# A change to a kernel

A Trainium2 kernel in raw Bass. Each change is traced through the code before it is run; then its result is given, and at the end why.

## The inputs

From the reference program:

~~~python
D_MODEL = 1024
BATCH = 1
SEQ = 256
DEPTH = 2
HEAD_DIM = 64
FOX_HEADS = 8
SB_HEADS = 8
DIFF_HEADS = 4
DIFF_VDIM = 2 * HEAD_DIM
FOX_WIDTH = FOX_HEADS * HEAD_DIM
SB_WIDTH = SB_HEADS * HEAD_DIM
DIFF_QK_WIDTH = DIFF_HEADS * 2 * HEAD_DIM
DIFF_V_WIDTH = DIFF_HEADS * DIFF_VDIM
BRANCH_WIDTH = 512
N_BRANCHES = 3
Q_BLOCK = 128
FFN_DIM = 3584
N_EXPERTS = 8
TOP_K = 2
RMS_EPS = 1e-6
ALIBI_MAX_BIAS = 8.0
N_DENSE = (DEPTH + 1) // 2
N_MOE = DEPTH // 2
SPLIT_SIZES = (FOX_WIDTH, FOX_WIDTH, FOX_WIDTH, FOX_HEADS,
               SB_WIDTH, SB_WIDTH, SB_WIDTH,
               DIFF_QK_WIDTH, DIFF_QK_WIDTH, DIFF_V_WIDTH,
               N_BRANCHES * D_MODEL)
IN_DIM = sum(SPLIT_SIZES)
kernel_name = 'hybrid_fox_stickbreak_diffattn_moe_block'
_drawn_inputs = setup_inputs
def setup_inputs(seed: int = 0) -> dict:
    key = jax.random.key(seed)
    ks = jax.random.split(key, 20)
    f32 = jnp.float32
    def nrm(k, shape, s):
        return jax.random.normal(k, shape, f32) * s
    return {
        'x': nrm(ks[0], (BATCH, SEQ, D_MODEL), 1.0),
        'c': nrm(ks[1], (BATCH, D_MODEL), 1.0),
        'w_ada': nrm(ks[2], (DEPTH, 2, D_MODEL, 3 * D_MODEL), D_MODEL ** -0.5),
        'b_ada': nrm(ks[3], (DEPTH, 2, 3 * D_MODEL), 0.01),
        'norm_g': 1.0 + nrm(ks[4], (DEPTH, 4, D_MODEL), 0.02),
        'w_in': nrm(ks[5], (DEPTH, D_MODEL, IN_DIM), D_MODEL ** -0.5),
        'fox_f_bias': 2.0 + nrm(ks[6], (DEPTH, FOX_HEADS), 0.5),
        'diff_lambda': nrm(ks[7], (DEPTH, 4, HEAD_DIM), 0.1),
        'diff_subln_g': 1.0 + nrm(ks[8], (DEPTH, DIFF_VDIM), 0.02),
        'w_branch': nrm(ks[9], (DEPTH, N_BRANCHES, BRANCH_WIDTH, D_MODEL), BRANCH_WIDTH ** -0.5),
        'w_out': nrm(ks[10], (DEPTH, D_MODEL, D_MODEL), D_MODEL ** -0.5),
        'ffn_w_gate': nrm(ks[11], (N_DENSE, D_MODEL, FFN_DIM), D_MODEL ** -0.5),
        'ffn_w_up': nrm(ks[12], (N_DENSE, D_MODEL, FFN_DIM), D_MODEL ** -0.5),
        'ffn_w_down': nrm(ks[13], (N_DENSE, FFN_DIM, D_MODEL), FFN_DIM ** -0.5),
        'moe_router': nrm(ks[14], (N_MOE, D_MODEL, N_EXPERTS), D_MODEL ** -0.5),
        'moe_w_gate': nrm(ks[15], (N_MOE, N_EXPERTS, D_MODEL, FFN_DIM), D_MODEL ** -0.5),
        'moe_w_up': nrm(ks[16], (N_MOE, N_EXPERTS, D_MODEL, FFN_DIM), D_MODEL ** -0.5),
        'moe_w_down': nrm(ks[17], (N_MOE, N_EXPERTS, FFN_DIM, D_MODEL), FFN_DIM ** -0.5),
    }
def setup_inputs(seed=0):
    import zlib
    import numpy as np
    out = dict(_drawn_inputs(seed))
    spreads = {}
    factors = {}
    for name, (base, spread) in spreads.items():
        noise = np.random.default_rng([zlib.crc32(name.encode()), seed]).standard_normal(out[name].shape)
        drawn = base * np.exp(spread * noise) if base else spread * noise
        out[name] = __import__('jax').numpy.asarray(drawn.astype(out[name].dtype))
    for name, factor in factors.items():
        out[name] = (out[name] * factor).astype(out[name].dtype)
    return out
~~~

## The kernel

This version passes the check below. Parts that the changes do not touch are left out, as marked.

~~~python
import math
from contextlib import ExitStack
import concourse.bass as bass
from concourse import mybir
F32 = mybir.dt.float32
F32R = mybir.dt.float32r
I32 = mybir.dt.int32
ACT = mybir.ActivationFunctionType
ALU = mybir.AluOpType
AX = mybir.AxisListType
P = 128
D = 1024
SEQ = 256
TILES = SEQ // P
KC = D // P
HEAD = 64
NE = 8
FFN = 3584
NB = 512
UC = 2
FB = FFN // NB
HALF = D // NB
FOX, SB, DIFF = range(3)
EPS = 1e-6
MASKED = -float(2 ** 100)
FAR = -1e38
RAW = 6
SPLIT = 4
AHEAD = SPLIT - 1
ADA = 2
MIX_UNITS = 80
STEP_UNITS = 12
PASS_UNITS = STEP_UNITS * FB
MAX_OVER = 3
COLS = 1 + NE + MAX_OVER + 1
W_OFF = {}
_at = 0
for _name, _w in (("q0", 512), ("k0", 512), ("v0", 512), ("ff", 8), ("q1", 512), ("k1", 512),
                  ("v1", 512), ("q2", 512), ("k2", 512), ("v2", 512), ("gl", 3 * D)):
    W_OFF[_name] = _at
    _at += _w
# ... lines 42 to 49 stand in the diff
    UNITS += [(_j, c, c == 0, c + UC == _k) for c in range(0, _k, UC)]
for _lo in (0, 4):
    for _c in range(HALF):
        UNITS += [(len(JOBS) - 2 + _c, c, c == 0, c + UC == KC) for c in (_lo, _lo + UC)]
assert len(UNITS) == MIX_UNITS
JOB_END = {u[0]: i for i, u in enumerate(UNITS)}
HEADS = [(FOX, h) for h in range(8)] + [(SB, h) for h in range(8)] + [(DIFF, h) for h in range(4)]
SCORE_AT = [13, 14, 16, 17, 19, 20, 22, 23] + [26, 27, 29, 30, 32, 33, 35, 36] + [39, 42, 45, 48]
def mixer_events():
    ev = [(0, "ff"), (1, "logf"), (2, "lam"), (3, "cum"), (4, "cumT"), (4, "lam2")]
    for n in range(3):
        e = 12 * n
        ev += [(e + 3, "evac", 3 * n), (e + 7, "evac", 3 * n + 1), (e + 11, "evac", 3 * n + 2)]
        ev += [(e + 5, "qkT", n, 0, 0), (e + 6, "qkT", n, 0, 1), (e + 9, "qkT", n, 1, 0), (e + 10, "qkT", n, 1, 1)]
    for k, at in enumerate(SCORE_AT):
        late = HEADS[k][0] == DIFF
        ev += [(at, "scores", k), (at + 1, "exp", k), (at + 3 + late, "probsT", k), (at + 5 + late, "values", k)]
        if late:
            ev.append((at + 2, "combine", k))
    ev += [(29, "oT", 0, 0), (30, "oT", 0, 1), (44, "oT", 1, 0), (45, "oT", 1, 1)]
# ... lines 70 to 78 stand in the diff
T_AT = {key: i for i, key in enumerate(T_USES)}
NT = len(T_USES)
NH = len(HEADS)
ADA_MIX = {0: [(0, 2), (1, 0), (1, 1), (1, 2)], 1: [(2, 2), (3, 0), (3, 1), (3, 2)]}
MIX_PIECES = 4 * KC
FFN_PIECES = 2 * KC
PIECE_AT = [2 + 2 * i for i in range(MIX_PIECES)]
PIECE_LEAD = AHEAD + 2
def region(s, part):
    return part if part < 2 else 2 + s % 2
def build(nc, x, c, w_ada, b_ada, norm_g, w_in, fox_f_bias, diff_lambda, diff_subln_g, w_branch,
          w_out, ffn_w_gate, ffn_w_up, ffn_w_down, moe_router, moe_w_gate, moe_w_up, moe_w_down, out):
    lam_init = [0.8 - 0.6 * math.exp(-0.3 * layer) for layer in range(2)]
    ctx = ExitStack()
    with ctx:
        def sb(name, shape, dt=F32, into=ctx):
            return into.enter_context(nc.sbuf_tensor(name, shape, dt))
        def sem(name):
            return ctx.enter_context(nc.semaphore(name))
        xs = sb("xs", [P, TILES, D])
        h = sb("h", [P, TILES, D])
        hT_hi = sb("hT_hi", [P, KC, SEQ], F32R)
        hT_lo = sb("hT_lo", [P, KC, SEQ], F32R)
        raw = sb("raw", [P, RAW, UC, NB])
        w_hi = sb("w_hi", [P, SPLIT, UC, NB], F32R)
        w_lo = sb("w_lo", [P, SPLIT, UC, NB], F32R)
        ada_piece = sb("ada_piece", [P, ADA, D])
        ada_sum = sb("ada_sum", [P, 4, D])
        ada_bias = sb("ada_bias", [P, D])
        mod_scale = sb("mod_scale", [P, D])
# ... lines 109 to 126 left out
        qkT = sb("qkT", [P, 2, 2, 4, SEQ], into=mix)
        staged = sb("staged", [P, TILES, NB], into=mix)
        oT_hi = sb("oT_hi", [P, 4, SEQ], F32R, into=mix)
        oT_lo = sb("oT_lo", [P, 4, SEQ], F32R, into=mix)
        o_rows = sb("o_rows", [P, 2, TILES, NB], into=mix)
        probs = sb("probs", [P, 2, 3 * P], into=mix)
        probsT = sb("probsT", [P, 2, 3 * P], into=mix)
# ... lines 134 to 187 left out
        ps = ctx.enter_context(nc.psum_tensor("ps", [P, 8, NB], F32))
# ... lines 189 to 191 left out
        hi_ready, lo_ready, unit_used = sem("hi_ready"), sem("lo_ready"), sem("unit_used")
# ... lines 193 to 203 left out
        job_read, merged_ready = sem("job_read"), sem("merged_ready")
# ... lines 205 to 210 left out
        t_filled, t_half, t_read = sem("t_filled"), sem("t_half"), sem("t_read")
# ... lines 212 to 233 left out
        MIX_AT = [0, MIX_UNITS + PASS_UNITS]
# ... lines 235 to 240 left out
            const, step, pas = u
            return step * STEP_UNITS + pas * PASS_UNITS + const
        def landings(u):
            const, step, pas = u
            return step * (16 * STEP_UNITS // RAW) + pas * (16 * PASS_UNITS // RAW) + 16 * (const // RAW + 1)
        def chunks(w):
            return w.rearrange("(c p) n -> p c n", p=P)
        def unit_source(layer, i):
            j, c0, _, _ = UNITS[i]
            kind, n, col = JOBS[j]
            if kind == "br":
                w, at = w_branch[layer, n], NB * col
            elif kind == "out":
                w, at = w_out[layer], NB * col
            elif kind == "gl":
                w, at = w_in[layer], W_OFF["gl"] + n * D + NB * col
            else:
                w, at = w_in[layer], W_OFF[f"{kind}{n}"]
            return chunks(w)[:, c0:c0 + UC, at:at + NB]
        def pair(j):
            return (j % 2) * 2 if j < len(JOBS) - 2 else 2 * JOBS[j][2]
        def half_rows(tile, n0=0):
            return tile.rearrange("p (a n) -> p a n", a=HALF)
        def y_banks(t):
            return ps[:, 0:4, :].rearrange("p (c t) n -> p t c n", t=TILES)[:, t]
        def by_chunk(tile):
            return tile.rearrange("p (a c) k -> p a (c k)", a=HALF)
        def by_tile(hT, c0=0, nc_=KC):
            return hT[:, c0:c0 + nc_, :].rearrange("p c (t k) -> p t c k", t=TILES)
        def ada_rows(s):
            return w_ada[s // 2, s % 2].rearrange("(p k) n -> k p n", k=KC)
# ... lines 272 to 280 stand in the diff
            def load_unit(u, src):
                if not (isinstance(u[1], int) and isinstance(u[2], int) and place(u) < RAW):
                    sp.wait_ge(lo_ready, place(u) - RAW + 1)
                sp.dma_start(raw[:, u[0] % RAW], src).then_inc(raw_landed[u[0] % RAW], 16)
            def load_piece(p, s, part, c0):
                if not (isinstance(p[1], int) and p[0] + p[1] < ADA):
                    sp.wait_ge(ada_used, p[1] + (p[0] - ADA + 1))
                w = ada_rows(s)
                row = w[c0] if isinstance(c0, int) else w[bass.ds(c0, 1)].rearrange("o p n -> p (o n)")
                sp.dma_start(ada_piece[:, p[0] % ADA], row[:, part * D:(part + 1) * D]
                             ).then_inc(ada_landed[p[0] % ADA], 16)
            def load_bias(k, s, part):
                if k:
                    sp.wait_ge(bias_used, k)
                sp.dma_start(ada_bias[0:1, :], b_ada[s // 2, s % 2:s % 2 + 1, part * D:(part + 1) * D]
                             ).then_inc(bias_landed, 16)
            def load_g(s):
                sp.wait_ge(scale_ready, s + 1)
                if s < 3:
                    sp.dma_start(g_pre[:], rows_of_g((s + 1) // 2, 2 * ((s + 1) % 2))).then_inc(gpre_landed, 16)
                if s:
                    sp.wait_ge(gate_ready, s)
                sp.dma_start(g_post[:], rows_of_g(s // 2, 2 * (s % 2) + 1)).then_inc(gpost_landed, 16)
            def mixer(layer):
                p = 0
                for i in range(MIX_UNITS):
                    if i == RAW:
                        if layer:
                            sp.wait_ge(unit_used, MIX_AT[1])
                        else:
                            sp.wait_ge(start_used, 2 * KC)
# ... lines 312 to 327 left out
                    load_unit((MIX_AT[layer] + i, 0, 0), unit_source(layer, i))
# ... lines 329 to 371 left out
            sp.wait_ge(unit_used, FFN_AT[1])
# ... lines 373 to 389 left out
        def _(pool):
# ... lines 391 to 396 left out
            own(nc.gpsimd.affine_select(out=ident[:], in_=ident[:], compare_op=ALU.not_equal, fill=1.0,
                                        base=0, pattern=[[-1, P]], channel_multiplier=1))
            own(nc.gpsimd.affine_select(out=tri[:], in_=ones[:], compare_op=ALU.is_ge, fill=0.0,
                                        base=0, pattern=[[1, P]], channel_multiplier=-1))
            nc.gpsimd.affine_select(out=tri_strict[:], in_=ones[:], compare_op=ALU.is_gt, fill=0.0,
                                    base=0, pattern=[[1, P]], channel_multiplier=-1).then_inc(consts_ready, 1)
            for layer in range(2):
                if layer:
                    pool.wait_ge(unit_used, MIX_AT[1])
# ... lines 406 to 410 left out
                own(nc.gpsimd.affine_select(out=pick[:, 0:1], in_=pick[:, 0:1], compare_op=ALU.is_ge, fill=0.0,
                                            base=7, pattern=[[0, 1]], channel_multiplier=-1))
                own(nc.gpsimd.affine_select(out=pick[:, 1:2], in_=pick[:, 1:2], compare_op=ALU.is_ge, fill=0.0,
                                            base=-8, pattern=[[0, 1]], channel_multiplier=1))
                own(nc.gpsimd.affine_select(out=pick[:, 1:2], in_=pick[:, 1:2], compare_op=ALU.is_ge, fill=0.0,
                                            base=15, pattern=[[0, 1]], channel_multiplier=-1))
                for m, op in enumerate((ALU.is_ge, ALU.is_gt)):
                    own(nc.gpsimd.affine_select(out=maskf[:, m * P:(m + 1) * P], in_=zeros[:, 0:P], compare_op=op,
                                                fill=MASKED, base=0, pattern=[[-1, P]], channel_multiplier=1))
                for b in range(TILES):
                    at = distf[:, b * P:(2 * b + 1) * P]
                    own(nc.gpsimd.iota(at, pattern=[[1, (b + 1) * P]], base=-b * P, channel_multiplier=-1,
                                       allow_small_or_imprecise_dtypes=True))
                    own(nc.gpsimd.affine_select(out=at, in_=at, compare_op=ALU.is_ge, fill=MASKED, base=b * P,
# ... lines 425 to 433 left out
            pool.wait_ge(unit_used, FFN_AT[1])
# ... lines 435 to 437 left out
            own(nc.gpsimd.iota(slots[:], pattern=[[1, P]], base=0, channel_multiplier=0,
                               allow_small_or_imprecise_dtypes=True))
            own(nc.gpsimd.iota(rank[:], pattern=[[0, TILES], [-1, NE]], base=NE, channel_multiplier=0,
                               allow_small_or_imprecise_dtypes=True))
            nc.gpsimd.iota(index[:], pattern=[[1, NE]], base=0, channel_multiplier=0,
                           allow_small_or_imprecise_dtypes=True).then_inc(moeconst_ready, 1)
        @block.tensor
        def _(pe):
            mm = nc.tensor.matmul
            def unit(u, banks, stationary, c0, opens, closes):
                s = u[0] % SPLIT
                pe.wait_ge(lo_ready, place(u) + 1)
                for t, bank in enumerate(banks):
                    for k in range(UC):
                        hi, lo = stationary(t, c0 + k)
                        mm(bank, hi, w_hi[:, s, k], start=opens and k == 0, stop=False)
                        mm(bank, hi, w_lo[:, s, k], start=False, stop=False)
                        last = mm(bank, lo, w_hi[:, s, k], start=False, stop=closes and k == UC - 1)
                return last.then_inc(unit_used, 1)
            def of(hi, lo):
                return lambda t, c: (hi[:, c, t * P:(t + 1) * P], lo[:, c, t * P:(t + 1) * P])
# ... lines 459 to 462 left out
            def close(s):
# ... lines 464 to 466 left out
                elif s == 1:
# ... lines 468 to 488 left out
            def mixer(layer):
# ... lines 490 to 493 left out
                def event(e):
                    what, key = e[1], e[1:]
                    if what == "ff":
                        take_t(key)
                        pe.wait_ge(wff_ready, layer + 1)
                        for t in range(TILES):
                            for k in range(KC):
                                hi, lo = of(hT_hi, hT_lo)(t, k)
                                o = psT[:, 8 * t:8 * t + 8]
                                mm(o, hi, wff_hi[:, k], start=k == 0, stop=False)
                                mm(o, hi, wff_lo[:, k], start=False, stop=False)
                                last = mm(o, lo, wff_hi[:, k], start=False, stop=k == KC - 1)
                        last.then_inc(t_filled, 1)
                    elif what == "cum":
# ... lines 508 to 512 left out
                    elif what == "cumT":
# ... lines 514 to 518 left out
                    elif what == "qkT":
                        _, _, n, qk, t = e
                        take_t(key)
                        pe.wait_ge(job_read, job_reads(layer, 3 * n + qk))
# ... lines 523 to 526 left out
                    elif what == "scores":
                        scores(e[2])
                    elif what == "probsT":
# ... lines 530 to 540 left out
                    elif what == "values":
                        values(e[2])
                    elif what == "oT":
# ... lines 544 to 553 left out
                    elif what == "mergedT":
                        half = e[2]
                        pe.wait_ge(merged_ready, 6 * layer + 5 + half)
                        if half == 0:
# ... lines 558 to 561 left out
                        for t in range(TILES):
                            for k in range(4):
                                last = nc.tensor.transpose(
                                    ps[:, 4 + 2 * half + t, k * P:(k + 1) * P],
                                    h[:, t, half * NB + k * P:half * NB + (k + 1) * P], ident[:])
                        last.then_inc(mT_filled, 1)
                def scores(k):
# ... lines 569 to 577 left out
                    if k in (0, 8, 16):
                        pe.wait_ge(t_read, uses0 + T_AT[("qkT", branch, 1, 1)] + 1)
# ... lines 580 to 582 left out
                    for m in range(maps):
                        bank = ps[:, 4 + (m if branch == DIFF else k % 2)]
                        for b in range(TILES):
# ... lines 586 to 592 left out
                            elif branch == SB:
                                mm(diag, ident_r[:], mask_r[:, 1], start=True, stop=False, skip_group_check=True)
                            else:
                                mm(o, slope_r[:, hd], dist_r[:, b * P:b * P + keys], start=True, stop=False,
                                   skip_group_check=True)
                            half = m if branch == DIFF else hd % 2
                            chunk = hd if branch == DIFF else hd // 2
                            rows = slice(half * HEAD, (half + 1) * HEAD)
                            last = mm(o, qkT[rows, n, 0, chunk, b * P:(b + 1) * P], qkT[rows, n, 1, chunk, 0:keys],
                                      start=False, stop=True, skip_group_check=True)
                    last.then_inc(scores_done, 1)
                def values(k):
                    branch, hd = HEADS[k]
                    n = branch % 2
                    pe.wait_ge(t_read, uses0 + T_AT[("probsT", k)] + 1)
                    if k:
                        pe.wait_ge(o_ready, heads0 + k)
                    if branch == FOX and k == 0:
                        pe.wait_ge(job_read, job_reads(layer, 2))
                    if branch == SB and k == 8:
                        pe.wait_ge(job_read, job_reads(layer, 5))
                    if branch == DIFF and k == 16:
                        pe.wait_ge(job_read, job_reads(layer, 8))
                    width, at = (P, (k % 2) * 2 * P) if branch == DIFF else (HEAD, (k % 4) * P)
                    for b in range(TILES):
                        o = psO[:, at + b * width:at + (b + 1) * width]
                        for s in range(b + 1):
                            last = mm(o, probsT[:, k % 2, (b + s) * P:(b + s + 1) * P],
                                      values_in[:, n, s, hd * width:(hd + 1) * width], start=s == 0, stop=s == b)
                    last.then_inc(values_done, 1)
                ev = list(EVENTS)
# ... lines 624 to 630 stand in the diff
                            else:
                                pe.wait_ge(job_read, job_reads(layer, before))
                        if kind == "br":
                            pe.wait_ge(t_read, uses0 + T_AT[("oT", n, 1)] + 1)
                    if kind == "out" and opens:
                        pe.wait_ge(mT_ready, 2 * layer + 1)
                    if kind == "out" and c0 == 4:
                        pe.wait_ge(mT_ready, 2 * layer + 2)
                    if kind == "br" or (kind == "out" and c0 < 4):
                        sta, first = of(oT_hi, oT_lo), c0
                    elif kind == "out":
                        sta, first = of(hT_hi, hT_lo), c0 - 4
                    else:
                        sta, first = of(hT_hi, hT_lo), c0
                    b0 = pair(j)
                    unit((MIX_AT[layer] + i, 0, 0), [ps[:, b0], ps[:, b0 + 1]], sta, first, opens, closes)
                    while ev and ev[0][0] == i:
                        event(ev.pop(0))
            def ffn(u0, pas, g0, dense):
                tiles = range(TILES if dense else 1)
                gates = [ps[:, 4 + t] for t in tiles]
                ups = [ps[:, 6 + t] for t in tiles] if dense else [ps[:, 5]]
                downs = [[ps[:, 2 * c + t] for t in tiles] for c in range(HALF)] if dense else \
                    [[ps[:, c]] for c in range(HALF)]
                sta = of(hT_hi, hT_lo) if dense else of(xg_hi, xg_lo)
                act_sta = of(aT_hi, aT_lo)
                def steps(f):
                    return pas * FB + (g0 + 0) + f
                def wide(at, step, banks):
                    for k in range(4):
                        unit((u0 + at + k, step, pas), banks, sta, UC * k, k == 0, k == 3)
                def down(at, step, closes=False):
                    for c in range(HALF):
                        for k in range(2):
                            last = unit((u0 + at + 2 * c + k, step, pas), downs[c], act_sta, UC * k, False,
                                        closes and k == 1)
                    return last
                def turn(f):
                    pe.wait_ge(act_done, steps(f) + 1)
                    for t in tiles:
                        for k in range(4):
                            last = nc.tensor.transpose(ups[t][:, k * P:(k + 1) * P], act_s[:, t, k * P:(k + 1) * P],
                                                       ident[:])
                    last.then_inc(aT_filled, 1)
                wide(0, 0, gates)
                if not (isinstance(pas, int) and pas == 0 and g0 == 0):
                    pe.wait_ge(aT_ready, steps(0))
                wide(4, 0, ups)
                if not dense:
# ... lines 680 to 689 left out
                with pe.Fori(1, FB) as f:
                    wide(8, f - 1, gates)
# ... lines 692 to 727 left out
            for t in range(TILES):
                o = ps[:, 0, t * NE:(t + 1) * NE]
                for k in range(KC):
                    hi, lo = of(hT_hi, hT_lo)(t, k)
                    mm(o, hi, wr_hi[:, k], start=k == 0, stop=False)
                    mm(o, hi, wr_lo[:, k], start=False, stop=False)
                    last = mm(o, lo, wr_hi[:, k], start=False, stop=k == KC - 1)
# ... lines 735 to 756 left out
        def _(act):
            own = Own(act, act_own)
            go = nc.scalar.activation
            def split(u):
                const, step, pas = u
                act.wait_ge(raw_landed[const % RAW], landings(u))
                if not (isinstance(step, int) and isinstance(pas, int) and place(u) < SPLIT):
                    act.wait_ge(unit_used, place(u) - SPLIT + 1)
# ... lines 765 to 772 left out
            def rstd(col, n, width, src, junk):
                own(go(junk, src, ACT.Square, accum_out=stat[:, col:col + 1]))
                own(go(stat[:, col + 4:col + 5], stat[:, col:col + 1], ACT.Ln, bias=eps_col[:, 0:1], scale=1.0 / width))
                go(stat[:, col + 8:col + 9], stat[:, col + 4:col + 5], ACT.Exp, scale=-0.5).then_inc(rstd_ready, 1)
# ... lines 777 to 782 left out
            def norm(s):
                act.wait_ge(sums_bcast, 1 + 3 * s)
                go(half_rows(mod_shift), ps[:, 4:6], ACT.Copy).then_inc(shift_ready, 1)
                for t in range(TILES):
                    if s:
                        act.wait_ge(x_ready, 2 * (s - 1) + t + 1)
                    elif t == 0:
                        act.wait_ge(x_landed, 16)
                    rstd(2 + t, 0, D, xs[:, t], h[:, t])
                for t in range(TILES):
                    act.wait_ge(hT_filled, 2 * s + t + 1)
                    go(by_tile(hT_hi)[:, t], ps[:, 4 + 2 * t:6 + 2 * t].rearrange("p a (c k) -> p (a c) k", k=P),
                       ACT.Copy).then_inc(hT_half, 1)
            def mixer(layer):
                heads0, uses0 = NH * layer, NT * layer
                base = MIX_AT[layer]
                def job_wait(j):
                    act.wait_ge(unit_used, base + JOB_END[j] + 1)
                def event(e):
                    what = e[1]
                    if what == "logf":
# ... lines 804 to 807 left out
                    elif what == "lam":
                        act.wait_ge(lam_a, layer + 1)
                        go(lam[:, 2:4], lam[:, 0:2], ACT.Exp).then_inc(lam_b, 1)
                    elif what == "cumT":
                        act.wait_ge(t_filled, uses0 + T_AT[e[1:]] + 1)
                        go(cumT[:], psT[:, 0:SEQ], ACT.Copy).then_inc(t_read, 1)
                    elif what == "evac":
                        j = e[2]
                        kind, n, _ = JOBS[j]
                        job_wait(j)
                        src = ps[:, pair(j):pair(j) + 2]
                        if kind == "v":
                            go(values_in[:, n % 2], src, ACT.Copy).then_inc(job_read, 1)
                        else:
                            go(staged[:], src, ACT.Copy, scale=HEAD ** -0.5 if kind == "q" else 1.0
                               ).then_inc(job_read, 1)
                    elif what == "qkT":
                        _, _, n, qk, t = e
                        act.wait_ge(t_filled, uses0 + T_AT[e[1:]] + 1)
                        go(qkT[:, n % 2, qk, :, t * P:(t + 1) * P], psT.rearrange("p (c k) -> p c k", k=P),
                           ACT.Copy).then_inc(t_read, 1)
                    elif what == "scores" and HEADS[e[2]][0] == SB:
# ... lines 830 to 836 left out
                    elif what == "exp":
                        k = e[2]
                        branch = HEADS[k][0]
                        before = k - 1 if branch == DIFF else k - 2
                        if before >= 0:
                            act.wait_ge(t_filled, uses0 + T_AT[("probsT", before)] + 1)
                        if branch == SB:
                            act.wait_ge(loga_ready, 8 * layer + k - 7)
                            go(probs[:, k % 2], soft[:, k % 2], ACT.Exp).then_inc(exp_done, 1)
                            return
                        act.wait_ge(max_ready, 12 * layer + (k + 1 if branch == FOX else k - 7))
                        for m in range(2 if branch == DIFF else 1):
                            bank, buf = (4 + m, m) if branch == DIFF else (4 + k % 2, k % 2)
                            for b in range(TILES):
                                at = slice(b * P, b * P + (b + 1) * P)
                                col = 2 * m + b
                                last = go(probs[:, buf, at], ps[:, bank, at], ACT.Exp,
                                          bias=hstat[:, k % 4, col:col + 1],
                                          accum_out=hstat[:, k % 4, 4 + col:5 + col])
                        last.then_inc(exp_done, 1)
                    elif what == "probsT":
                        k = e[2]
                        act.wait_ge(t_filled, uses0 + T_AT[e[1:]] + 1)
                        go(probsT[:, k % 2], psT[:, 0:3 * P], ACT.Copy).then_inc(t_read, 1)
                    elif what == "oT":
                        _, _, n, t = e
                        act.wait_ge(t_filled, uses0 + T_AT[e[1:]] + 1)
                        go(by_tile(oT_hi, 0, 4)[:, t], psT.rearrange("p (c k) -> p c k", k=P), ACT.Copy
                           ).then_inc(t_half, 1)
                    elif what == "diffscale":
# ... lines 867 to 875 stand in the diff
                        go(staged[:], ps[:, pair(j):pair(j) + 2], ACT.Sigmoid).then_inc(job_read, 1)
                    elif what == "mergedT":
                        half = e[2]
                        act.wait_ge(mT_filled, 2 * layer + half + 1)
                        dst = by_tile(hT_hi, 0, 4) if half else by_tile(oT_hi, 0, 4)
                        for t in range(TILES):
                            last = go(dst[:, t], ps[:, 4 + 2 * half + t].rearrange("p (c k) -> p c k", k=P), ACT.Copy)
                        last.then_inc(mT_half, 1)
                act.wait_ge(small_landed, 64 * (layer + 1))
                go(wff_hi[:], wff[:], ACT.Copy).then_inc(wff_half, 1)
                act.wait_ge(mixconst_ready, layer + 1)
                for b in range(4):
                    go(slope_r[:, b], ident[:], ACT.Copy, scale=2.0 ** (-2 * (b + 1)))
                go(dist_r[:], distf[:], ACT.Copy)
                go(mask_r[:], maskf.rearrange("p (m k) -> p m k", m=2), ACT.Copy).then_inc(mask_ready, 1)
                limit = base + MIX_UNITS + (AHEAD if layer == 0 else 0)
                for e in EVENTS:
                    split_to(min(base + e[0] + 1 + AHEAD, limit))
                    event(e)
                split_to(limit)
            def ffn(u0, pas, g0, dense):
                n = TILES if dense else 1
                gates = ps[:, 4:4 + n]
                ups = ps[:, 6:8] if dense else ps[:, 5:6]
                def steps(f):
                    return pas * FB + g0 + f
                def silu(f, at, step):
                    act.wait_ge(unit_used, place((u0 + at, step, pas)))
                    if not (isinstance(f, int) and dense):
                        act.wait_ge(act_done, steps(f))
                    go(gate_s[:, 0:n], gates, ACT.Silu).then_inc(silu_done, 1)
                def turned(f):
                    act.wait_ge(aT_filled, steps(f) + 1)
                    for t in range(n):
                        last = go(by_tile(aT_hi, 0, 4)[:, t], ups[:, t].rearrange("p (c k) -> p c k", k=P), ACT.Copy)
                    last.then_inc(aT_half, 1)
                def splits(at, step, k):
                    for i in range(k):
                        split((u0 + at + i, step, pas))
                if not dense:
                    splits(0, 0, AHEAD)
                    act.wait_ge(unit_used, place((u0, 0, pas)))
# ... lines 918 to 942 left out
            act.wait_ge(unit_used, MIX_UNITS)
# ... lines 944 to 947 left out
            split_to(MIX_AT[1] + AHEAD)
            use_exp_ln()
            act.wait_ge(unit_used, MIX_AT[1])
# ... lines 951 to 954 left out
            act.wait_ge(unit_used, FFN_AT[1])
# ... lines 956 to 971 left out
            act.wait_ge(unit_used, passes * PASS_UNITS + FFN_AT[1])
# ... lines 973 to 976 left out
        def _(dve):
            own = Own(dve, dve_own)
            tt, ts, stt = nc.vector.tensor_tensor, nc.vector.tensor_scalar, nc.vector.scalar_tensor_tensor
            copy = nc.vector.tensor_copy
            reduce = nc.vector.tensor_reduce
            def split(u):
                dve.wait_ge(hi_ready, place(u) + 1)
                tt(w_lo[:, u[0] % SPLIT], raw[:, u[0] % RAW], w_hi[:, u[0] % SPLIT].bitcast(F32), ALU.subtract
# ... lines 985 to 990 left out
            def piece(p, s, part, c0, bias=None):
# ... lines 992 to 998 left out
                col = c_silu[:, c0:c0 + 1] if isinstance(c0, int) else c_cur[:, 0:1]
                ins = stt(total, w, col, total if bias is None else ada_bias[:], ALU.mult, ALU.add)
# ... lines 1001 to 1004 left out
            def close(s):
                dve.wait_ge(sums_bcast, 3 + 3 * s)
                dve.wait_ge(gpost_landed, 16 * (s + 1))
                tt(half_rows(mod_gate), ps[:, 6:8], half_rows(g_post), ALU.mult).then_inc(gate_ready, 1)
                dve.wait_ge(gate_ready, s + 1)
                dve.wait_ge(rstd_ready, 4 + 4 * s)
                for t in range(TILES):
                    y = y_banks(t) if s < 3 else half_rows(y_acc[:, t])
                    own(stt(half_rows(h[:, t]), y, stat[:, 8 + t:9 + t], half_rows(mod_gate), ALU.mult, ALU.mult))
                    tt(xs[:, t], xs[:, t], h[:, t], ALU.add).then_inc(x_ready, 1)
            def norm(s):
# ... lines 1016 to 1020 left out
                for t in range(TILES):
                    dve.wait_ge(rstd_ready, 4 * s + t + 1)
                    own(stt(h[:, t], xs[:, t], stat[:, 10 + t:11 + t], mod_scale[:], ALU.mult, ALU.mult))
                    tt(h[:, t], h[:, t], mod_shift[:], ALU.add).then_inc(h_ready, 1)
                for t in range(TILES):
                    dve.wait_ge(hT_half, 2 * s + t + 1)
                    tt(by_tile(hT_lo)[:, t], ps[:, 4 + 2 * t:6 + 2 * t].rearrange("p a (c k) -> p (a c) k", k=P),
                       by_tile(hT_hi)[:, t].bitcast(F32), ALU.subtract).then_inc(hT_ready, 1)
            def mixer(layer):
                heads0, uses0 = NH * layer, NT * layer
                base = MIX_AT[layer]
                def event(e):
                    what = e[1]
                    if what == "ff":
                        dve.wait_ge(t_filled, uses0 + T_AT[e[1:]] + 1)
                        tt(fgate[:, 0], psT[:, 0:16].rearrange("p (t n) -> p t n", t=TILES),
# ... lines 1037 to 1039 left out
                    elif what == "lam":
                        own(tt(tail[:, 0:P].rearrange("p (a n) -> p a n", a=2), dl[:, 0::2], dl[:, 1::2], ALU.mult))
# ... lines 1042 to 1045 left out
                        stt(fgate[:, 3], fgate[:, 0], 0.0, fgate[:, 2], ALU.min, ALU.subtract).then_inc(logf_ready, 1)
                    elif what == "cum":
# ... lines 1048 to 1053 left out
                    elif what == "lam2":
                        dve.wait_ge(lam_b, layer + 1)
                        own(tt(lam[:, 4:5], lam[:, 3:4], lam[:, 2:3], ALU.subtract))
                        own(ts(lam[:, 5:6], lam[:, 4:5], -lam_init[layer], None, ALU.add))
                        own(ts(subln[:], subln[:], 1.0 - lam_init[layer], None, ALU.mult))
                    elif what == "scores":
                        k = e[2]
                        branch = HEADS[k][0]
                        if branch == SB:
# ... lines 1063 to 1070 left out
                            tt(soft[:, k % 2], z, tail[:], ALU.subtract).then_inc(loga_ready, 1)
# ... lines 1072 to 1080 left out
                    elif what == "combine":
# ... lines 1082 to 1094 left out
                        last.then_inc(comb_done, 1)
                    elif what == "values":
                        k = e[2]
                        branch, hd = HEADS[k]
                        width, at = (P, (k % 2) * 2 * P) if branch == DIFF else (HEAD, (k % 4) * P)
                        src = psO[:, at:at + 2 * width].rearrange("p (t n) -> p t n", t=TILES)
                        dst = o_rows[:, branch % 2, :, hd * width:(hd + 1) * width]
                        if branch == FOX:
                            s = hstat[:, k % 4]
                            dve.wait_ge(exp_done, heads0 + k + 1)
                            own(nc.vector.reciprocal(s[:, 8:10], s[:, 4:6]))
                            dve.wait_ge(values_done, heads0 + k + 1)
                            tt(dst, src, s[:, 8:10].unsqueeze(2).to_broadcast([P, TILES, HEAD]), ALU.mult
                               ).then_inc(o_ready, 1)
                        else:
                            dve.wait_ge(values_done, heads0 + k + 1)
                            copy(dst, src).then_inc(o_ready, 1)
                    elif what == "diffnorm":
                        dve.wait_ge(o_ready, heads0 + NH)
                        own(tt(values_in[:, 1], o_rows[:, 0], o_rows[:, 0], ALU.mult))
                        reduce(dstat[:, 0], values_in[:, 1].rearrange("p t (n k) -> p (t n) k", k=P), AX.X, ALU.add
                               ).then_inc(dsum_ready, 1)
                    elif what == "diffscale":
                        dve.wait_ge(drstd_ready, layer + 1)
                        o = o_rows[:, 0].rearrange("p t (n k) -> p (t n) k", k=P)
                        own(tt(o, o, dstat[:, 1].unsqueeze(2).to_broadcast([P, 8, P]), ALU.mult))
                        tt(o, o, subln[:].unsqueeze(1).to_broadcast([P, 8, P]), ALU.mult).then_inc(dscaled, 1)
                    elif what == "oT":
                        _, _, n, t = e
                        dve.wait_ge(t_half, 6 * layer + 2 * n + t + 1)
                        tt(by_tile(oT_lo, 0, 4)[:, t], psT.rearrange("p (c k) -> p c k", k=P),
# ... lines 1126 to 1133 stand in the diff
                            tt(dst, br, staged[:], ALU.mult).then_inc(merged_ready, 1)
                        else:
                            own(tt(staged[:], br, staged[:], ALU.mult))
                            tt(dst, dst, staged[:], ALU.add).then_inc(merged_ready, 1)
                    elif what == "mergedT":
                        half = e[2]
                        dve.wait_ge(mT_half, 2 * layer + half + 1)
                        hi, lo = (hT_hi, hT_lo) if half else (oT_hi, oT_lo)
                        for t in range(TILES):
                            last = tt(by_tile(lo, 0, 4)[:, t], ps[:, 4 + 2 * half + t].rearrange("p (c k) -> p c k", k=P),
                                      by_tile(hi, 0, 4)[:, t].bitcast(F32), ALU.subtract)
                        last.then_inc(mT_ready, 1)
                dve.wait_ge(wff_half, layer + 1)
                tt(wff_lo[:], wff[:], wff_hi[:].bitcast(F32), ALU.subtract).then_inc(wff_ready, 1)
                limit = base + MIX_UNITS + (AHEAD if layer == 0 else 0)
                p = 0
                for i in range(MIX_UNITS):
                    split_to(min(base + i + 1 + AHEAD, limit))
                    for e in EVENTS:
                        if e[0] == i:
                            event(e)
                    while p < MIX_PIECES and PIECE_AT[p] <= i:
                        s, part = ADA_MIX[layer][p // KC]
                        piece((PIECE0[2 * layer] + p, 0), s, part, p % KC,
                              BIAS0[2 * layer] + p // KC if p % KC == 0 else None)
                        p += 1
            def ffn(u0, pas, g0, dense):
                n = TILES if dense else 1
                ups = ps[:, 6:8] if dense else ps[:, 5:6]
                def steps(f):
                    return pas * FB + g0 + f
                def splits(at, step, k):
                    for i in range(k):
                        split((u0 + at + i, step, pas))
                def product(f, at, step):
                    dve.wait_ge(silu_done, steps(f) + 1)
                    dve.wait_ge(unit_used, place((u0 + at, step, pas)))
                    tt(act_s[:, 0:n], gate_s[:, 0:n], ups, ALU.mult).then_inc(act_done, 1)
                def turned(f):
                    dve.wait_ge(aT_half, steps(f) + 1)
                    for t in range(n):
                        last = tt(by_tile(aT_lo, 0, 4)[:, t], ups[:, t].rearrange("p (c k) -> p c k", k=P),
                                  by_tile(aT_hi, 0, 4)[:, t].bitcast(F32), ALU.subtract)
                    last.then_inc(aT_ready, 1)
# ... lines 1178 to 1208 left out
            def gathered_low():
                tt(by_chunk(xg_lo), ps[:, 6:8], by_chunk(xg_hi).bitcast(F32), ALU.subtract).then_inc(xg_ready, 1)
            def gather_sum(pas):
# ... lines 1212 to 1214 left out
                for t in range(TILES):
                    dve.wait_ge(scattered, pas * 2 + t + 1)
                    dst = half_rows(y_acc[:, t])
                    stt(dst, ps[:, 2 + 4 * t:4 + 4 * t], cur_w[:, t:t + 1], dst, ALU.mult, ALU.add).then_inc(summed, 1)
# ... lines 1219 to 1227 left out
            def routing():
                bc = lambda col: col.unsqueeze(2).to_broadcast([P, TILES, NE])
                own(copy(rt[:, 0], ps[:, 0, 0:2 * NE].rearrange("p (t e) -> p t e", t=TILES)))
                for a in range(2):
                    logits, equal, first, hot = rt[:, 5 * a], rt[:, 5 * a + 1], rt[:, 5 * a + 2], rt[:, 5 * a + 3]
                    own(reduce(rs[:, 2 * a], logits, AX.X, ALU.max))
                    own(tt(equal, logits, bc(rs[:, 2 * a]), ALU.is_equal))
                    own(tt(first, equal, rank[:], ALU.mult))
                    own(reduce(rs[:, 2 * a + 1], first, AX.X, ALU.max))
                    own(tt(hot, first, bc(rs[:, 2 * a + 1]), ALU.is_equal))
                    if a == 0:
                        own(stt(rt[:, 5], hot, FAR, logits, ALU.mult, ALU.add))
                tt(rs[:, 4], rs[:, 2], rs[:, 0], ALU.subtract).then_inc(wdiff_ready, 1)
                tt(route[:, 1], rt[:, 3], rt[:, 8], ALU.add).then_inc(sel_ready, 1)
# ... lines 1242 to 1244 left out
                own(tt(rs[:, 8], rs[:, 5], rs[:, 7], ALU.mult))
                tt(rt[:, 4], rt[:, 3], bc(rs[:, 7]), ALU.mult)
                own(tt(rt[:, 9], rt[:, 8], bc(rs[:, 8]), ALU.mult))
                tt(route[:, 2], rt[:, 4], rt[:, 9], ALU.add)
# ... lines 1249 to 1256 left out
                for j in range(MAX_OVER):
                    own(stt(rt[:, 12 + j, 0], rt[:, 11, 0], float(j + 1), rt[:, 10, 0], ALU.is_equal, ALU.mult))
                    own(tt(rt[:, 12 + j, 1], rt[:, 12 + j, 0], index[:], ALU.mult))
                    own(reduce(expert_f[:, j:j + 1], rt[:, 12 + j, 1], AX.X, ALU.add))
                    own(tt(rt[:, 16:19].rearrange("p q t e -> p (q t) e"), flat,
# ... lines 1262 to 1287 left out
            split_to(MIX_AT[1] + AHEAD)
# ... lines 1289 to 1294 left out
            tt(wr_lo[:], wr[:], wr_hi[:].bitcast(F32), ALU.subtract).then_inc(wr_ready, 1)
# ... lines 1296 to 1309 left out
def kernel(**inputs):
# ... lines 1311 to 1316 left out
    for name in _INS:
        a = _np.ascontiguousarray(inputs[name])
        arrays[f"in_{name}_dram"] = a
        args.append(nc.dram_tensor(f"in_{name}_dram", a.shape, _mybir.dt.from_np(a.dtype), kind="ExternalInput").ap())
    for i, (shape, dtype) in enumerate(_OUTS):
        dt = _mybir.dt.from_np(_np.dtype(dtype))
        args.append(nc.dram_tensor(f"out_{i}_dram", shape, dt, kind="ExternalOutput").ap())
# ... lines 1324 to 1326 left out
~~~

## The check

Each version is built for the chip and then run in the instruction-level simulator with its race detector on. The run must end, and the outputs must be finite and agree with the reference within bounds. A version can fail by a data race, a semaphore race, a deadlock, NaN or inf, wrong values, a read of memory that it has not written, or a refusal by the build. The simulator fills memory that was never written with NaN and refuses most reads of bytes that still belong to an earlier tile.

## Change 1, to the kernel above

~~~diff
--- before.py
+++ after.py
@@ -42,8 +42,8 @@
 JOBS = [(kind, n, 0) for n in range(3) for kind in "qkv"]
 for _n in range(3):
     for _c in range(HALF):
-        JOBS += [("br", _n, _c), ("gl", _n, _c)]
-JOBS += [("out", 0, 0), ("out", 0, 1)]
+        JOBS += [("gl", _n, _c), ("br", _n, _c)]
+JOBS += [("out", 0, 1), ("out", 0, 0)]
 UNITS = []
 for _j, (_kind, _n, _c) in enumerate(JOBS[:-2]):
     _k = 4 if _kind == "br" else KC
@@ -70,9 +70,10 @@
     ev += [(55, "diffnorm"), (56, "diffscale"), (58, "oT", 2, 0), (59, "oT", 2, 1)]
     for n in range(3):
         for c in range(HALF):
+            ev.append((JOB_END[9 + 4 * n + 2 * c], "gates", n, c))
             ev.append((JOB_END[9 + 4 * n + 2 * c + 1], "merge", n, c))
     ev += [(69, "mergedT", 0), (75, "mergedT", 1)]
-    order = {"evac": 0, "merge": 0, "values": 2, "probsT": 3, "oT": 4, "qkT": 5, "scores": 6}
+    order = {"evac": 0, "gates": 0, "merge": 0, "values": 2, "probsT": 3, "oT": 4, "qkT": 5, "scores": 6}
     return sorted(ev, key=lambda x: (x[0], order.get(x[1], 1)))
 EVENTS = mixer_events()
 T_USES = [e[1:] for e in EVENTS if e[1] in ("ff", "cum", "cumT", "qkT", "probsT", "oT")]
@@ -272,9 +273,9 @@
         def rows_of_g(layer, k):
             return norm_g[layer, k:k + 1, :].partition_broadcast(P)
         def job_reads(layer, j):
-            return 15 * layer + (j + 1 if j < 9 else 9 + (j - 8) // 2)
+            return 15 * layer + (j + 1 if j < 9 else 9 + (j - 7) // 2)
         def merges(layer, j):
-            return 6 * layer + (j - 9) // 2 + 1
+            return 6 * layer + (j - 8) // 2
         block = ctx.enter_context(nc.Block())
         @block.sync
         def _(sp):
@@ -624,7 +625,7 @@
                 for i, (j, c0, opens, closes) in enumerate(UNITS):
                     kind, n, col = JOBS[j]
                     if opens:
-                        before = {len(JOBS) - 2: j - 1, len(JOBS) - 1: j - 3}.get(j, j - 2)
+                        before = j - 2
                         if before >= 0:
                             if JOBS[before][0] == "br":
                                 pe.wait_ge(merged_ready, merges(layer, before))
@@ -867,9 +868,9 @@
                         act.wait_ge(dsum_ready, layer + 1)
                         own(go(dstat[:, 1], dstat[:, 0], ACT.Ln, bias=eps_col[:, 0:1], scale=1.0 / P))
                         go(dstat[:, 1], dstat[:, 1], ACT.Exp, scale=-0.5).then_inc(drstd_ready, 1)
-                    elif what == "merge":
+                    elif what == "gates":
                         _, _, n, col = e
-                        j = 9 + 4 * n + 2 * col + 1
+                        j = 9 + 4 * n + 2 * col
                         job_wait(j)
                         if n or col:
                             act.wait_ge(merged_ready, 6 * layer + 2 * n + col)
@@ -1126,8 +1127,9 @@
                            by_tile(oT_hi, 0, 4)[:, t].bitcast(F32), ALU.subtract).then_inc(t_read, 1)
                     elif what == "merge":
                         _, _, n, col = e
-                        j = 9 + 4 * n + 2 * col
-                        dve.wait_ge(job_read, job_reads(layer, j + 1))
+                        j = 9 + 4 * n + 2 * col + 1
+                        dve.wait_ge(job_read, job_reads(layer, j - 1))
+                        dve.wait_ge(unit_used, base + JOB_END[j] + 1)
                         br = ps[:, pair(j):pair(j) + 2]
                         dst = h[:, :, col * NB:(col + 1) * NB]
                         if n == 0:
~~~

### Trace

1. The hunks, in order.
 - JOBS: each (n, c) becomes gl then br, and the last two become ("out",0,1), ("out",0,0). This touches UNITS, `pair`, JOB_END, the weight order and PSUM banks 0-3.
 - Events: a new "gates" event at the end of the gl job, order 0. "merge" stays at the end of the second job, which is now br.
 - `job_reads` and `merges`: rounding changed (job_read, merged_ready).
 - PE: `before = j - 2` for every job.
 - ACT: the Sigmoid into `staged` moves to "gates", with the gl index.
 - DVE: merge reads the br job at +1, waits on job_read for j - 1, and gains a unit_used wait.

2. Unit numbers. Jobs 0-8 take 4 units each, 0-35. Each (n, c) pair takes 4 + 2 = 6 units, 36-71, and the out jobs take 72-79, so the assert on 80 holds. Old order: br(0,0) 36-37, gl(0,0) 38-41, br(0,1) 42-43, gl(0,1) 44-47. New order: gl(0,0) 36-39, br(0,0) 40-41, gl(0,1) 42-45, br(0,1) 46-47. For n=1: gl 48-51, br 52-53, gl 54-57, br 58-59. For n=2: gl 60-63, br 64-65, gl 66-69, br 70-71. Every br job now runs four units later than before.

3. Counters. Does `job_reads` match the increments? Nine evacs, then one Sigmoid per gl: j=9 gives 9 + 1 = 10, j=11 gives 11, j=19 gives 15. `merges`: j=10 gives 1, j=12 gives 2, j=20 gives 6. Both match, and 15 and 6 per layer are unchanged. This closes.

4. Banks. `pair` gives gl (odd j) banks 2,3 and br (even j) banks 0,1. Job 21 is ("out",0,1), hence banks 2,3; its `before` is 19, a gl, so job_read 15 frees them. Job 22 is column 0 on banks 0,1; its `before` is 20, a br, so merged_ready 6 frees them. Jobs 9 and 10 look back to 7 and 8, with job_read 8 and 9. `unit_source` takes `at = NB * col` from the same JOBS entry, and `y_banks` still finds column c in banks 2c, 2c+1. No bank fault here.

5. `staged` and the merge. Gates(0,1) at event 45 waits merged_ready 1, which merge(0,0) at 41 provides. Merge waits job_read for the gl and `unit_used` for base + JOB_END[j] + 1, so the br matmuls have completed before DVE reads their bank. For n > 0 the in-place `own(tt(staged...))` precedes the add that raises merged_ready, and ACT's next Sigmoid waits for that count. No deadlock appears in this chain: gates(0,1) at 45 needs only units through 45 and a merge at event 41.

6. Does the later br still read its own branch's oT? `oT_hi` is `[P, 4, SEQ]`, with no slot index, and likewise `oT_lo`. The fixed events are `(29, "oT", 0, 0), (30, "oT", 0, 1), (44, "oT", 1, 0), (45, "oT", 1, 1)` and `(58, "oT", 2, 0), (59, "oT", 2, 1)`; the diff does not move them. Before the change, br(0,1) ended at unit 43, ahead of event 44, and br(1,1) at unit 55, ahead of 58. Now br(0,1) is units 46-47, after events 44 and 45.

7. Who guards this? The br opening wait is `pe.wait_ge(t_read, uses0 + T_AT[("oT", n, 1)] + 1)`, with n=0: a lower bound met at event 30. It does not stop a later overwrite. On ACT, `act.wait_ge(t_filled, ...)` followed by `go(by_tile(oT_hi, 0, 4)[:, t], ...)` waits only for the PE transposes. Those transposes come at events 44 and 45, before unit 46 in PE program order. Thus t_filled says nothing about br(0,1) having read oT, and at unit 46 branch 1's output is already entering the buffer.

8. Is ACT's write ordered against PE's read at all? Take the second site: unit 58 (br(1,1), c0=0), event 58, unit 59 (c0=2). After unit 58 PE issues the oT(2,0) transposes and raises t_filled; ACT then writes oT_hi chunks 0-3 for t=0. PE meanwhile enters unit 59, reading `hi[:, c, 0:128]` for chunks 2 and 3. Its `opens` is false, so its only wait is `lo_ready` at place + 1. ACT ran `split_to(base + e[0] + 1 + AHEAD)` before its event 58, covering units through 61, and DVE split unit 59 at i=55. That wait can therefore be met before the oT write, and nothing orders the two accesses. DVE's write of oT_lo for t=0 against unit 59's lo reads is the same case.
 The left-out PE lines of the oT branch could hold waits before its transposes, but those cannot order unit 59 after ACT's later write.

9. The first site in time is event 45 followed by unit 46. PE's scores for k=18 stands after oT(1,1) at event 45, and part of its waits is left out. Unit 46 itself waits merged_ready 1 (event 41), the old t_read and lo_ready (splits through unit 48 precede ACT's event 45). None of the printed waits covers ACT's write of oT_hi for t=1 or DVE's of oT_lo. Even if a hidden wait ordered them, br(0,1) would multiply branch 1's rows with branch 0's weights, a wrong value.

10. The third site: mergedT(0) at event 69 makes ACT write oT_hi, and `tt(by_tile(lo...))` write oT_lo, with the merged half. br(2,1) now reads oT at units 70-71 instead of 66-67. Lines 558-561 for half 0 are left out, but they stand before the transposes. Unit 70's printed waits are merged_ready for job 18, the t_read of oT(2,1) and lo_ready, all reachable before that write. The PSUM section of the Trainium skill says that matmuls start and complete in program order; that orders PE against itself, not against ACT or DVE.

11. Weighing. Counters, banks and the out swap are consistent, and no cyclic wait was found. The shared oT buffer is overwritten while a delayed br job still has reads ahead: at 45/46, 58/59 and 69/70. The values would also be wrong, but that is seen only by comparing outputs at the end, whereas the unordered accesses between PE and ACT or DVE are met in layer 0 while the kernel runs. The forecast is a data race on oT_hi or oT_lo.

Verdict before the run: it fails with a data race (chance of passing: 3 in 100).

### Result

The version failed with a data race.

~~~text
RaceCondition: Single-core race (core 0)
WRITE(oT_hi) without proper synchronization with prior op READ(oT_hi) which is PE instruction #902, but this WRITE is only synchronized with PE instructions through #887.
Prior Instruction I-2634 :  PE Matmult out=[dt.float32@ps_set+512:[[4096, 128], [1, 512]]] in=[dt.float32r@w_hi_set+2048:[[4096, 128], [1, 512]], dt.float32r@oT_hi_set+128:[[1024, 128], [1, 128]]] start_tensor_calc=True stop_tensor_calc=False tile_size=(128, 128) tile_position=(0, 0) 
Current Instruction I-6020 : ACT Activation wait:S[t_filled]>=36 out=[dt.float32r@oT_hi_set+128:[[1024, 128], [256, 4], [1, 128]]] in=[dt.float32@ps_set+3072:[[4096, 128], [1, 512]], 0, 1, 0] func=ActivationFunctionType.Copy  update:S[t_half]++1
~~~

## Trying a fix

Step 9's site: `t_filled` 36 is oT(1,1); PE #887 ends its transposes. Eight score matmuls plus seven of unit 46 give #902, br(0,1)'s read at `oT_hi` +128. Each overwrite's transposes must follow the last br unit: 47, 59, 71. Moving events needs no second buffer.

~~~diff
--- before.py
+++ after.py
@@ -67,11 +67,11 @@
         if late:
             ev.append((at + 2, "combine", k))
-    ev += [(29, "oT", 0, 0), (30, "oT", 0, 1), (44, "oT", 1, 0), (45, "oT", 1, 1)]
-    ev += [(55, "diffnorm"), (56, "diffscale"), (58, "oT", 2, 0), (59, "oT", 2, 1)]
+    ev += [(29, "oT", 0, 0), (30, "oT", 0, 1), (47, "oT", 1, 0), (48, "oT", 1, 1)]
+    ev += [(55, "diffnorm"), (56, "diffscale"), (59, "oT", 2, 0), (60, "oT", 2, 1)]
     for n in range(3):
         for c in range(HALF):
             ev.append((JOB_END[9 + 4 * n + 2 * c], "gates", n, c))
             ev.append((JOB_END[9 + 4 * n + 2 * c + 1], "merge", n, c))
-    ev += [(69, "mergedT", 0), (75, "mergedT", 1)]
+    ev += [(71, "mergedT", 0), (75, "mergedT", 1)]
     order = {"evac": 0, "gates": 0, "merge": 0, "values": 2, "probsT": 3, "oT": 4, "qkT": 5, "scores": 6}
     return sorted(ev, key=lambda x: (x[0], order.get(x[1], 1)))
~~~

PE now raises `t_filled` or `mT_filled` after units 47, 59 and 71, so the ACT and DVE writes follow every old br read. Units 52, 64 and 72 still follow the new data, and `T_AT` is rebuilt from EVENTS. The main risk is a left-out wait in the oT or mergedT branch that fixes the old order; the printed waits show no cycle. A pass is likely. Chance of passing: 87 in 100.

The patched version passed the check.

The pass confirms that moving the three groups of events ends the reported race and brings no deadlock or wrong value in the simulator; the patched version was not run on a chip. It cures the fault. The moves to 59 and 71 were not tested alone. The "Eight score matmuls" rest partly on left-out lines. Given up is the overlap of mergedT(0) with units 70-71; a second slot for both oT tensors, 8 KiB more per partition, would be another way, and it was not tried.

## Why change 1 failed

The rule, from the code and the race report: a write into a reused buffer must be ordered after the last old read. Before the change br(0,1) ended at unit 43, ahead of the transposes at 44, so ACT's wait on them covered it.

A chip could give wrong values too: the Trainium skill's architecture page calls unsynchronised access to the same memory a real hazard.

The trace in hindsight. The forecast was right, for the real cause. Steps 6, 7 and 9 decided it.

Step 8 has one false number: "DVE split unit 59 at i=55". By the same reading that gives ACT units through 61 at event 58, i=55 reaches 55 + 1 + 3 = 59 exclusive, so unit 58; unit 59 comes at i=56. The race there is unaffected. The bodies of `split_to` are left out.

Step 9 left part of the waits in scores open; the message shows that they did not order the write. The sites at 58/59 and 69/70 were not reported, and the patched version has neither.

To carry over. When a reorder delays a job that reads a single-slot buffer, check that each write refilling that buffer is still ordered after the delayed reads. A wait for the new data's transposes covers only reads issued before them.
